# A change to a kernel

A Trainium2 kernel in raw Bass. Each change is traced through the code before it is run; then its result is given, and at the end why.

## The inputs

From the reference program:

~~~python
D_MODEL = 1024
BATCH = 1
SEQ = 256
DEPTH = 2
N_MIXERS = 4
EPS = 1e-6
MACARON_W = 0.5
D_FF = 2816
ROPE_BASE = 10000.0
REL_BUCKETS = 32
REL_MAX_DIST = 128
MLA_HEADS = 16
MLA_Q_RANK = 384
MLA_KV_RANK = 256
MLA_NOPE = 64
MLA_ROPE = 32
MLA_V = 64
MLA_Q_BLOCK = 128
RWKV_HEAD = 64
RWKV_HEADS = D_MODEL // RWKV_HEAD
RWKV_DECAY_LORA = 64
RWKV_A_LORA = 64
RWKV_GATE_LORA = 160
RWKV_GN_EPS = 64e-5
MOBA_HEADS = 16
MOBA_HEAD_DIM = D_MODEL // MOBA_HEADS
MOBA_BLOCK = 256
MOBA_TOPK = 3
MOBA_Q_CHUNK = 32
RET_HEADS = 4
RET_DK = D_MODEL // RET_HEADS
RET_DV = 2 * D_MODEL // RET_HEADS
RET_CHUNK = 128
RET_GN_EPS = 1e-5
DEPTH_2 = 1
CTX_LEN = 256
GRID_W = 64
MIX_WIDTH = D_MODEL
HY_WIDTH = MIX_WIDTH // 2
HG_WIDTH = MIX_WIDTH - HY_WIDTH
HG_HEADS = 4
HG_HEAD_DIM = HG_WIDTH // HG_HEADS
HY_ORDER = 2
HY_SHORT = 3
HY_BANDS = 16
HY_POS_DIM = 2 * HY_BANDS + 1
HY_FILTER_HIDDEN = 64
HY_DECAY_TARGET = 1e-2
HY_FAST_DECAY = 0.3
HY_SLOW_DECAY = 1.5
HY_WINDOW_SHIFT = 0.05
def setup_inputs(seed=0):
    out = dict(first_inputs(seed))
    for name, value in second_inputs(seed + 1).items():
        if name != "x":
            out[name + "_2"] = value
    return out
def setup_inputs(seed=0):
    import zlib
    import numpy as np
    out = dict(_drawn_inputs(seed))
    spreads = {}
    factors = {'mla_q_norm': 4.717,
     'rwkv_wd1': 4.492,
     'rwkv_wd2': 4.583,
     'rwkv_a0': 3.289,
     'rwkv_gn_b': 6.034,
     'ctx_2': 8.0,
     'c_ctx_2': 8.0,
     'norm1_g_2': 2.968,
     'hy_conv_b_2': 6.742,
     'hy_pos_b1_2': 3.593,
     'hy_freq1_2': 8.0,
     'hy_freq2_2': 8.0,
     'hy_norm_g_2': 4.83,
     'hg_lb_2': 6.098,
     'hg_norm_g_2': 6.924,
     'norm2_g_2': 5.123}
    for name, (base, spread) in spreads.items():
        noise = np.random.default_rng([zlib.crc32(name.encode()), seed]).standard_normal(out[name].shape)
        drawn = base * np.exp(spread * noise) if base else spread * noise
        out[name] = jnp.asarray(drawn.astype(out[name].dtype))
    for name, factor in factors.items():
        out[name] = (out[name] * factor).astype(out[name].dtype)
    return out
~~~

## The kernel

This version passes the check below. Parts that the changes do not touch are left out, as marked.

~~~python
from contextlib import ExitStack
import numpy as np
import concourse.bass as bass
from concourse import mybir
P = 128
D = 1024
KT = D // P
T = 256
TT = T // P
FF = 2816
FG = 256
NG = FF // FG
NFFN = 4
SLOT = 2048
NRING = 4
E_RING = 12
NADA = 4
EPS = 1e-6
HEADS = 16
NOPE, ROPE = 64, 32
QK = NOPE + ROPE
HD = 64
CH = 64
NCH = T // CH
GN_EPS = 64e-5
HYW = 512
HGH = 4
GRID = 64
NE = 16
CAP = 2 * T // NE
EFF = 2048
SEQ_MLA = 0
SEQ_RWKV = 12
SEQ_B2 = 32
SEQ_MOE = 52
PER_EXPERT = 24
ADA_FIRST = 2
N_MODS = 72 + 72 + 48
# ... lines 39 to 41 left out
ALU = mybir.AluOpType
ACT = mybir.ActivationFunctionType
AXX = mybir.AxisListType.X
def layout(sizes):
    at, out = 0, {}
    for name, n in sizes:
        out[name] = (at, n)
        at += n
    return out, at
VEC, NVEC = layout([
# ... lines 52 to 57 left out
NLEV = 7
CON, NCON = layout([
# ... lines 60 to 62 left out
BIG, NBIG = layout([
    ("cos", 2 * T), ("sin", 2 * T), ("sinq", 2 * T), ("cosq", 2 * P), ("inv", 4 * T),
])
WIN, NWIN = layout([("win", TT * 2 * HYW), ("zT", T)])
def shape_constants():
    con = np.zeros((P, NCON), np.float32)
    def put(name, a):
        o, n = CON[name]
        con[:, o:o + n] = np.asarray(a).reshape(P, n)
# ... lines 72 to 100 left out
    def put_big(name, a):
        o, n = BIG[name]
        big[:, o:o + n] = np.asarray(a).reshape(P, n)
# ... lines 104 to 111 left out
    def by_tile(a):
        return a.reshape(TT, P, -1).transpose(1, 0, 2)
# ... lines 114 to 122 left out
    first, last = np.log(1e-2) / 1.5, np.log(1e-2) / 0.3
# ... lines 124 to 138 left out
def cols(a):
    a = np.asarray(a).reshape(-1)
    return a.reshape(-1, P).T
def k_major(w):
    k = w.shape[0] // P
    return w.reshape(k, P, -1).transpose(1, 0, 2).reshape(P, -1)
def slots(w):
    n = -(-w.shape[1] // SLOT)
    out = np.zeros((P, n * SLOT), np.float32)
    out[:, :w.shape[1]] = w
    return out.reshape(P, n, SLOT).transpose(1, 0, 2)
# ... lines 150 to 152 left out
    def put(name, a):
        o, n = VEC[name]
        a = np.asarray(a)
        vec[:a.shape[0], o:o + n] = a
# ... lines 157 to 213 left out
def build(nc, a, out):
    with ExitStack() as ctx:
        def sb(name, n, dt=F32):
            return ctx.enter_context(nc.sbuf_tensor(name, [P, n], dt))
        sems = {}
        def sem(name):
            if name not in sems:
                sems[name] = ctx.enter_context(nc.semaphore(name))
            return sems[name]
# ... lines 223 to 237 left out
        ARENA = 32368
        arena = sb("arena", ARENA)
# ... lines 240 to 243 left out
        ps = ctx.enter_context(nc.psum_tensor("ps", [P, 8, 512], F32))
        def v(name, i=0, n=1):
            o, _ = VEC[name]
            return vec[:, o + i:o + i + n]
        def k(name, i=0, n=None):
            o, m = CON[name]
            return con[:, o + i:o + i + (m if n is None else n)]
        def ar(off, n):
            assert off + n <= ARENA, (off, n)
            return arena[:, off:off + n]
        def tiles(ap, b=T):
            return ap.rearrange("p (a b) -> p a b", b=b)
# ... lines 256 to 259 left out
        ident, ones, blk = k("ident"), k("ones"), k("blk")
        def slot(seq):
            s = seq % NRING
            return ring[:, s * SLOT:(s + 1) * SLOT]
        def ada_slot(j):
            return tiles(ar(ADA0 + j * SLOT, SLOT), D)
        def acc(m):
            return ps[:, 2 + m // 2, (m % 2) * T:(m % 2 + 1) * T]
        def half(bank, m):
            return ps[:, bank + m // 2, (m % 2) * T:(m % 2 + 1) * T]
        def norm_sums(i):
            return ps[:, 0 if i == 10 else 7, 0:T]
        def bc(ap, n):
            return ap.unsqueeze(2).to_broadcast([ap.shape[0], ap.shape[1], n])
        def bcm(ap, n):
            return ap.unsqueeze(1).to_broadcast([ap.shape[0], n, ap.shape[1]])
        m_c = tiles(ar(0, 6 * T))
# ... lines 277 to 321 left out
        def bigt(name, n):
            o, m = BIG[name]
            return big[:, o:o + m].rearrange("p (a b) -> p a b", b=n)
# ... lines 325 to 347 left out
        HY_CONV, HY_TURN, HY_FORWARD, HY_INVERSE, HY_NORM = 6, 10, (11, 14), (13, 16), 17
        e_h = tiles(ar(0, TT * D), D)
        e_aff = ar(2048, TT * NE).rearrange("p (t e) -> p t e", t=TT)
        e_rank = ar(2080, TT * NE).rearrange("p (t e) -> p t e", t=TT)
        e_tie = ar(2112, TT * NE).rearrange("p (t e) -> p t e", t=TT)
        e_row = ar(2144, T)
        e_st = ar(2400, 16)
        e_cmp = tiles(ar(8432, 8 * T))
        e_early = tiles(ar(2672, TT * T))
        e_sel = ar(3184, TT * NE * CAP).rearrange("p (t e c) -> p t e c", t=TT, c=CAP)
        e_rep = ar(4208, P)
        e_diag = tiles(ar(4336, TT * NE * P), P)
        e_back = tiles(ar(8432, NE * T))
        e_x = tiles(ar(12528, KT * NE * CAP), NE * CAP)
        e_four = ar(12528, 4 * TT * NE * CAP)
        e_xe = tiles(ar(16624, KT * CAP), CAP)
        e_s = ar(20976, 512)
        e_h2 = ar(21488, 512)
        e_hT = tiles(ar(22000, 512), P)
        e_y = ar(22512, 512)
        e_bk = ar(23024, T)
        o_row = e_h
        def e_slot(j):
            j %= E_RING
            if j < NRING:
                return slot(SEQ_MOE + j)
            return (ar(16880, SLOT), ar(16880 + SLOT, SLOT), *(ar(ARENA - n * SLOT, SLOT) for n in (4, 3, 2, 1)),
                    hT[:, :], sq[:, :])[j - NRING]
        CTX_AT = 4
        FILTER_AT, FILTER_STEPS = 3, 7
# ... lines 378 to 397 left out
        for s in range(16):
            what = "hy" if s < 6 else ("q", "i", "zf", "zb", "g")[(s - 6) // 2]
            B2_UNITS.append((s, what, False))
            if what in ("i", "zf", "zb"):
                B2_UNITS.append((s, what, True))
        B2_LAST = [max(u for u, unit in enumerate(B2_UNITS) if unit[0] == s) for s in range(16)]
        @block.sync
        def _(sp):
            head = 2 * P
            def start():
                for dst, src in ((xT[:, :], a["xT"]), (vec[:, :], a["vec"]), (con[:, 0:head], a["con"][:, 0:head])):
                    sp.dma_start(dst, src).then_inc(sem("start_landed"), 16)
            def tables():
                sp.dma_start(con[:, head:], a["con"][:, head:]).then_inc(sem("tables_landed"), 16)
                sp.dma_start(c_rows[:, D:], a["c_rows"][:, D:]).then_inc(sem("tables_landed"), 16)
            def ada_round(r, wait):
                for j in range(NADA):
                    if wait:
                        sp.wait_ge(sem("ada_used"), 4 * r - 3 + j)
                    sp.dma_start(ada_slot(j).rearrange("p a b -> p (a b)"), a["ada"][4 * r + j, :, :]) \
                        .then_inc(sem(f"ada_landed{j}"), 16)
            def ffn_group(t):
                sp.wait_ge(sem("gate_used"), t + 1)
                sp.dma_start(gate_w[:, :], a["ffn_gate"][t, :, :]).then_inc(sem("gate_landed"), 16)
                sp.wait_ge(sem("gate_up_ready"), 2 * t + 1)
                sp.dma_start(up_w[:, :], a["ffn_up"][t, :, :]).then_inc(sem("up_landed"), 16)
                sp.wait_ge(sem("down_used"), t + 1)
                sp.dma_start(down_w[:, :], a["ffn_down"][t, :, :]).then_inc(sem("down_landed"), 16)
            def ffn(n, lo=0, hi=NG):
                with sp.Fori(lo + NG * n, hi + NG * n) as t:
                    ffn_group(t)
                    if n < 2:
                        ada_round(t + ADA_FIRST, True)
            def load(seq):
                if seq >= NRING:
                    name, n = slot_done(seq - NRING)
                    sp.wait_ge(sem(name), n)
                sp.dma_start(slot(seq), a["ring_w"][seq, :, :]).then_inc(sem(f"ring_landed{seq % NRING}"), 16)
            def expert_load(e, j):
                dst = e_slot(j)
                if j < 8:
                    d = sp.dma_start(dst, a["w1"][8 * e + j, :, :])
                elif j < 16:
                    d = sp.dma_start(dst, a["w3"][8 * e + (j - 8), :, :])
                else:
                    d = sp.dma_start(tiles(dst, D), a["w2"][8 * e + (j - 16), :, :, :].rearrange("t p n -> p t n"))
                d.then_inc(sem(f"ring_landed{j % E_RING}"), 16)
# ... lines 445 to 480 left out
            with sp.Fori(0, NE - 1) as e:
                for j in range(E_RING, PER_EXPERT):
                    sp.wait_ge(sem("moe_slot"), PER_EXPERT * e + (j - E_RING + 1))
                    expert_load(e, j)
                for j in range(E_RING):
                    sp.wait_ge(sem("moe_slot"), PER_EXPERT * e + (PER_EXPERT - E_RING + j + 1))
                    expert_load(e + 1, j)
            for j in range(E_RING, PER_EXPERT):
                sp.wait_ge(sem("moe_slot"), PER_EXPERT * (NE - 1) + j - E_RING + 1)
                expert_load(NE - 1, j)
            sp.wait_ge(sem("row_ready"), 1)
# ... lines 492 to 494 left out
        def _(pe):
            mm, tr = nc.tensor.matmul, nc.tensor.transpose
            def landed(seq):
                pe.wait_ge(sem(f"ring_landed{seq % NRING}"), 16 * (seq // NRING + 1))
            def norm(i):
                for kt in range(KT):
                    pe.wait_ge(sem("squares"), 4 * i + kt // 2 + 1)
                    last = mm(norm_sums(i), ones, sq3[:, kt, :], start=kt == 0, stop=kt == KT - 1)
                last.then_inc(sem("norm_sum"), 1)
            def h_part(i, kt):
                pe.wait_ge(sem("h_ready"), KT * (i - 1) + kt + 1)
            def open_banks(b0, signals=()):
                for b in range(4):
                    mm_ = mm(ps[:, b0 + b, :], zeros[:, 0:P], zeros[:, :], start=True, stop=False, skip_group_check=True)
                    if b < len(signals):
                        mm_.then_inc(sem(signals[b]), 1)
# ... lines 511 to 550 left out
            def k_outer(out_of, seq0, rhs3, done):
                for kt in range(KT):
                    if kt % 2 == 0:
                        landed(seq0 + kt // 2)
                    for m in range(KT):
                        last = mm(out_of(m), slot(seq0 + kt // 2)[:, (kt % 2) * D + m * P:(kt % 2) * D + (m + 1) * P],
                                  rhs3[:, kt, :], start=(kt == 0 and m % 2 == 0), stop=kt == KT - 1,
                                  skip_group_check=True)
                    if kt % 2 == 1:
                        last.then_inc(sem(done), 1)
# ... lines 561 to 638 left out
            def heads(bank, lhs, rhs, start=True, stop=True):
                for kt in range(KT):
                    for r in (slice(0, 64), slice(64, 128)):
                        last = mm(ps[r, bank, kt * HD:(kt + 1) * HD], lhs[r, kt, :], rhs[r, :] if len(rhs.shape) == 2 else rhs[r, kt, :],
                                  start=start and (stop or kt == 0), stop=stop, skip_group_check=True)
                return last
            def blocks(bank, lhs, rhs, to=None):
                for kt in range(KT):
                    for q in range(4) if to is None else (0, 2):
                        r, i, j, o = (q, q % 2, q % 2, q) if to is None else (q, 1, 0, q + 1) if to == "below" else (q + 1, 0, 1, q)
                        r, o = slice(32 * r, 32 * r + 32), slice(32 * o, 32 * o + 32)
                        last = mm(ps[o, bank, kt * HD + 32 * j:kt * HD + 32 * j + 32], lhs[r, kt, 32 * i:32 * i + 32],
                                  rhs[r, kt, 32 * j:32 * j + 32], start=True, stop=True, skip_group_check=True)
                return last
            def rwkv():
# ... lines 654 to 729 left out
                for c in range(NCH + 1):
                    cut = slice(c * CH, (c + 1) * CH)
                    if c < NCH:
# ... lines 733 to 748 left out
                        if c < NCH - 1:
                            heads(4, c_bt[c], c_t[c], start=False).then_inc(sem("rw_ds"), 1)
                        heads(o, c_rb[c], c_t[c], start=False).then_inc(sem("rw_o"), 1)
                    if c > 0:
                        pe.wait_ge(sem("rw_yb"), c)
# ... lines 754 to 824 left out
            def hgrn():
# ... lines 826 to 840 left out
                def level(n, kk, qq):
                    for d in range(2):
                        for tt in range(TT):
                            for h in range(HGH):
                                last = mm(ps[:, 4 * (n % 2) + 2 * d + tt, h * P:(h + 1) * P],
                                          kk(d)[:, h, tt * P:(tt + 1) * P], qq(d)[:, h, tt * P:(tt + 1) * P],
                                          start=True, stop=True)
                    last.then_inc(sem("hg_level"), 1)
# ... lines 849 to 866 left out
                for h in range(HGH):
# ... lines 868 to 870 left out
                    for d in range(2):
# ... lines 872 to 874 left out
                        last = mm(o[:, (1 - d) * P:(2 - d) * P], g_v[:, d, e0], g_X[:, d, h, :],
                                  start=False, stop=d == 1, skip_group_check=True)
                last.then_inc(sem("hg_out"), 1)
                pe.wait_ge(sem("hg_os"), 2)
# ... lines 879 to 881 left out
            def hyena_turn():
                pe.wait_ge(sem("hy_conv"), 1)
                pe.wait_ge(sem("filter_done"), 2)
                h_part(8, KT - 1)
                for tt in range(TT):
                    for w in range(3):
                        for j in range(4):
                            last = tr(ps[:, 2 + 3 * tt + w, j * P:(j + 1) * P], y_c[:, 4 * w + j, tt * P:(tt + 1) * P], ident)
                        last.then_inc(sem("hy_turned"), 1)
            def hyena_forward(o):
                cos, sinq = bigt("cos", T), bigt("sinq", T)
                if o == 0:
                    pe.wait_ge(sem("hy_rows"), 6)
                else:
                    pe.wait_ge(sem("hy_z"), 1)
                for ft in range(2):
                    for b, table in ((2, cos), (4, sinq)):
                        for tt in range(TT):
                            u = y_t[:, tt, 0:HYW] if o == 0 else y_z[:, tt, :]
                            last = mm(ps[:, b + ft, :], table[:, tt, ft * P:(ft + 1) * P], u, start=tt == 0, stop=tt == 1)
                last.then_inc(sem("hy_u"), 1)
            def hyena_inverse(o):
                inv = bigt("inv", T)
                pe.wait_ge(sem("hy_y"), o + 1)
                for tt in range(TT):
                    for f in range(4):
                        y = y_cc[:, f, :] if f < 2 else y_ss[:, f - 2, :]
                        last = mm(ps[:, 6 + tt, :], inv[:, f, tt * P:(tt + 1) * P], y, start=f == 0, stop=f == 3)
                last.then_inc(sem("hy_v"), 1)
            def hyena_back():
                pe.wait_ge(sem("hy_normed"), 1)
                for m in range(4):
                    for tt in range(TT):
                        last = tr(ps[:, 2 + m, tt * P:(tt + 1) * P], y_m[:, tt, m * P:(m + 1) * P], ident)
                    last.then_inc(sem("hy_back"), 1)
            def b2_out():
                pe.wait_ge(sem("hy_mixed"), 4)
                pe.wait_ge(sem("hg_mixed"), 1)
                k_outer(acc, 48, mix3, "proj_slot")
            def routing():
                for tt in range(TT):
                    for kt in range(KT):
                        h_part(9, kt)
                        last = tr(ps[:, 2 * tt + kt // 4, (kt % 4) * P:(kt % 4 + 1) * P], h3[:, kt, tt * P:(tt + 1) * P], ident)
                last.then_inc(sem("e_turned"), 1)
                for tt in range(TT):
                    for kt in range(KT):
                        last = mm(ps[:, 4, tt * NE:(tt + 1) * NE], h3[:, kt, tt * P:(tt + 1) * P], v("rw", kt * NE, NE),
                                  start=kt == 0, stop=kt == KT - 1)
                last.then_inc(sem("e_turned"), 1)
                pe.wait_ge(sem("e_aff"), 2)
                for tt in range(TT):
                    last = tr(ps[0:NE, 5, tt * P:(tt + 1) * P], e_aff[:, tt, :], ident)
                last.then_inc(sem("e_aff_t"), 1)
                pe.wait_ge(sem("e_rows"), 3)
                for e in range(NE):
                    mm(half(0, e), ident[0:NE, e:e + 1].to_broadcast([NE, P]), e_row[0:NE, :], start=True, stop=True) \
                        .then_inc(sem("e_spread"), 1)
                pe.wait_ge(sem("e_select"), 1)
                rep = e_four.rearrange("p (t e c) -> p t e c", t=TT, c=P)
                for e in range(NE):
                    for tt in range(TT):
                        last = mm(half(0, e)[:, tt * P:(tt + 1) * P], rep[:, tt, e, :], e_diag[:, tt * NE + e, :],
                                  start=True, stop=True)
                    if e % 2:
                        last.then_inc(sem("e_backs"), 1)
                for kt in range(KT):
                    pe.wait_ge(sem("e_back"), kt + 1)
                    for tt in range(TT):
                        last = mm(ps[:, kt, :], e_h[:, tt, kt * P:(kt + 1) * P],
                                  e_sel[:, tt, :, :].rearrange("p e c -> p (e c)"), start=tt == 0, stop=tt == 1)
                    last.then_inc(sem("e_gathers"), 1)
                pe.wait_ge(sem("e_gather"), KT)
            def experts():
                open_banks(4)
                with pe.Fori(0, NE) as e:
                    def weights(j):
                        before = SEQ_MOE // NRING if j % E_RING < NRING else 0
                        pe.wait_ge(sem(f"ring_landed{j % E_RING}"), 16 * (PER_EXPERT // E_RING) * e
                                   + 16 * (before + j // E_RING + 1))
                        return e_slot(j)
                    pe.wait_ge(sem("moe_x"), e + 1)
                    for part in range(2):
                        for kt in range(KT):
                            w = weights(8 * part + kt)
                            for n in range(4):
                                last = mm(ps[32 * n:32 * n + 32, part, :], e_xe[:, kt, :], w[:, n * 512:(n + 1) * 512],
                                          start=kt == 0, stop=kt == KT - 1, skip_group_check=True)
                            last.then_inc(sem("moe_slot"), 1)
                    pe.wait_ge(sem("moe_h"), e + 1)
                    for i in range(4):
                        last = tr(ps[:, 2, i * P:(i + 1) * P], e_h2[:, i * P:(i + 1) * P], ident)
                    last.then_inc(sem("moe_turned"), 1)
                    pe.wait_ge(sem("moe_hT"), e + 1)
                    for j in range(8):
                        w = weights(16 + j)
                        for t2 in range(2):
                            n, i = (2 * j + t2) // 4, (2 * j + t2) % 4
                            for nn in range(2):
                                q = 64 * nn + 32 * t2
                                last = mm(ps[q:q + 32, 3, :], e_hT[:, i, 32 * n:32 * n + 32],
                                          w[:, t2 * D + nn * 512:t2 * D + (nn + 1) * 512],
                                          start=j == 0, stop=j == 7, skip_group_check=True)
                        last.then_inc(sem("moe_slot"), 1)
                    pe.wait_ge(sem("moe_y"), e + 1)
                    for i in range(4):
                        for nn in range(2):
                            r = slice(64 * nn, 64 * nn + 64)
                            last = mm(half(4, 4 * nn + i), e_y[r, i * P:(i + 1) * P], e_bk[r, :],
                                      start=False, stop=True, skip_group_check=True)
                    last.then_inc(sem("moe_o"), 1)
            pe.wait_ge(sem("zeros"), 1)
            open_banks(2, ("gate_used", "gate_up_ready", "down_used"))
            pe.wait_ge(sem("start_landed"), 48)
            norm(0)
            ffn(0, 1)
            norm(1)
            mla()
            norm(2)
            ffn(1, 3)
            norm(3)
# ... lines 1003 to 1019 left out
            for tt in range(TT):
                for kt in range(KT):
                    h_part(10, kt)
                    last = tr(ps[:, 2 * tt + kt // 4, (kt % 4) * P:(kt % 4 + 1) * P], h3[:, kt, tt * P:(tt + 1) * P], ident)
            last.then_inc(sem("row_turned"), 1)
        @block.scalar
        def _(act):
            f = nc.scalar.activation
            def copy(dst, src):
                return f(dst, src, ACT.Copy)
            def two(ap):
                return ap.rearrange("p b (h t) -> p (b h) t", t=T)
            n_root = [0]
            def root(buf):
                n_root[0] += 1
                act.wait_ge(sem("root_in"), n_root[0])
                f(buf, buf, ACT.Sqrt).then_inc(sem("root_out"), 1)
# ... lines 1037 to 1050 left out
            def modulated(i, ready, layer, s):
                at = 72 * layer + 24 * s
                norm(i, ready, shift=mods[:, at:at + 8])
            def ffn_group(t):
                for ft in range(2):
                    act.wait_ge(sem("gate_up_ready"), 2 * t + ft + 2)
                    f(sil3[:, ft, :], ps[:, ft, 0:T], ACT.Silu).then_inc(sem("silu_ready"), 1)
            def ffn(n, lo=0, hi=NG):
                with act.Fori(lo + NG * n, hi + NG * n) as t:
                    ffn_group(t)
            def mla():
# ... lines 1062 to 1092 left out
            def heads(bank):
                return tiles(ps[:, bank, :], HD)
# ... lines 1095 to 1214 left out
            def hyena_back():
                for m in range(4):
                    act.wait_ge(sem("hy_back"), m + 1)
                    f(mix3[:, m, :], ps[:, 2 + m, 0:T], ACT.Copy, scale=v("hy_norm_g", m)).then_inc(sem("hy_mixed"), 1)
            def routing():
                act.wait_ge(sem("e_turned"), 1)
                copy(e_h, ps[:, 0:4, :].rearrange("p (t b) c -> p t (b c)", t=TT)).then_inc(sem("e_rows"), 1)
                act.wait_ge(sem("e_aff"), 1)
                f(e_aff, e_aff, ACT.Exp).then_inc(sem("e_rows"), 1)
                act.wait_ge(sem("e_aff_t"), 1)
                copy(e_row[0:NE, :], ps[0:NE, 5, 0:T]).then_inc(sem("e_rows"), 1)
                for b in range(8):
                    act.wait_ge(sem("e_backs"), b + 1)
                    copy(e_back[:, 2 * b:2 * b + 2, :], ps[:, b, :].rearrange("p (h t) -> p h t", t=T)).then_inc(sem("e_back"), 1)
                for kt in range(KT):
                    act.wait_ge(sem("e_gathers"), kt + 1)
                    copy(e_x[:, kt, :], ps[:, kt, :]).then_inc(sem("e_gather"), 1)
            def experts():
                with act.Fori(0, NE) as e:
                    act.wait_ge(sem("moe_slot"), PER_EXPERT * e + 8)
                    f(e_s, ps[:, 0, :], ACT.Silu).then_inc(sem("moe_silu"), 1)
                    act.wait_ge(sem("moe_turned"), e + 1)
                    copy(e_hT, ps[:, 2, :].rearrange("p (i c) -> p i c", c=P)).then_inc(sem("moe_hT"), 1)
                    act.wait_ge(sem("moe_slot"), PER_EXPERT * e + PER_EXPERT)
                    copy(e_y, ps[:, 3, :]).then_inc(sem("moe_y"), 1)
            act.wait_ge(sem("c_landed"), 16)
            f(c_rows[:, 0:D], c_rows[:, 0:D], ACT.Silu).then_inc(sem("c_ready"), 1)
            act.wait_ge(sem("start_landed"), 48)
            modulated(0, None, 0, 0)
            ffn(0)
            act.wait_ge(sem("tables_landed"), 32)
            f(c_rows[:, D:], c_rows[:, D:], ACT.Silu).then_inc(sem("c_ready"), 1)
            modulated(1, 1, 0, 1)
            mla()
            modulated(2, 2, 0, 2)
# ... lines 1250 to 1272 left out
        def _(pool):
            nc.gpsimd.memset(zeros[:, :], 0.0).then_inc(sem("zeros"), 1)
            pool.wait_ge(sem("h_ready"), 5 * KT)
            for c in range(NCH):
                for buf in (c_t[c], c_tt[c]):
                    nc.gpsimd.tensor_copy(buf, bcm(k("i64"), KT)).then_inc(sem("rw_ident"), 1)
        @block.vector
        def _(dve):
            n_order = [0]
            def done(ins):
                n_order[0] += 1
                ins.then_inc(sem("dve_order"), 1)
                dve.wait_ge(sem("dve_order"), n_order[0])
            tt_, ts, stt, cp = (nc.vector.tensor_tensor, nc.vector.tensor_scalar, nc.vector.scalar_tensor_tensor,
                                nc.vector.tensor_copy)
            red = nc.vector.tensor_reduce
            def two(ap):
                return ap.rearrange("p b (h t) -> p (b h) t", t=T)
            n_root = [0]
            def inverse_root(ins, buf):
                n_root[0] += 1
                ins.then_inc(sem("root_in"), 1)
                dve.wait_ge(sem("root_out"), n_root[0])
                done(nc.vector.reciprocal(buf, buf))
            def norm(i, src, dst, scale, name="h_scaled"):
                dve.wait_ge(sem("norm_sum"), i + 1)
                inverse_root(ts(rstd[:, :], norm_sums(i), 1.0 / D, EPS, ALU.mult, ALU.add), rstd[:, :])
                for m in range(KT):
                    stt(out=dst[:, m, :], in0=src[:, m, :], scalar=scale[:, m:m + 1], in1=rstd[:, :], op0=ALU.mult, op1=ALU.mult) \
                        .then_inc(sem(name), 1)
            def scale_of(at, g, src=mods, to=0):
                done(stt(out=coef[:, to:to + 8], in0=src[:, at:at + 8], scalar=1.0, in1=g, op0=ALU.add, op1=ALU.mult))
            def gate_of(at, factor):
                done(ts(coef[:, 8:16], mods[:, at:at + 8], factor, None, ALU.mult))
            def residual(src=None):
                for m in range(KT):
                    stt(out=x3[:, m, :], in0=acc(m) if src is None else src(m), scalar=coef[:, 8 + m:9 + m],
                        in1=x3[:, m, :], op0=ALU.mult, op1=ALU.add).then_inc(sem("x_ready"), 1)
            def ada_round(r, row, context=False, junk=sq):
                def dot(w, which, col, out_at, buf, done_sem):
                    nc.vector.tensor_tensor_reduce(buf[:, out_at * D:(out_at + 1) * D], w, c_rows[:, which * D:(which + 1) * D],
                                                   1.0, 0.0, ALU.mult, ALU.add, dots[:, col:col + 1]).then_inc(sem(done_sem), 1)
# ... lines 1315 to 1327 left out
                dve.wait_ge(sem("ada_used"), 4 * r + 4)
                cp(mods[:, bass.ds(8 * r, 8)], dots[:, 0:8]).then_inc(sem("ada_kept"), 1)
                if context:
                    dve.wait_ge(sem("ada_context"), 9 * (r - 18) + 8)
                    cp(cmods[:, bass.ds(8 * (r - 18), 8)], dots[:, 8:16]).then_inc(sem("ada_context"), 1)
            def hidden(t):
                for ft in range(2):
                    dve.wait_ge(sem("silu_ready"), 2 * t + ft + 1)
                    tt_(hid3[:, ft, :], sil3[:, ft, :], ps[:, ft, T:2 * T], ALU.mult).then_inc(sem("hid_ready"), 1)
# ... lines 1337 to 1360 left out
            def ada_bias(lo, hi, kept):
                dve.wait_ge(sem("ada_kept"), kept)
                done(tt_(mods[:, lo:hi], mods[:, lo:hi], v("ada_b", lo, hi - lo), ALU.add))
            def mixed(n):
                dve.wait_ge(sem("proj_slot"), 4 * n + 4)
                residual()
            def mla():
# ... lines 1368 to 1380 left out
                done(tt_(m_k[64:96, 0, :], m_k[64:96, 0, :], m_rope[64:96, 0, :], ALU.add))
                cp(m_k[64:96, 1:HEADS, :], bcm(m_k[64:96, 0, :], HEADS - 1)).then_inc(sem("mla_k_rope"), 1)
                for b in range(8):
                    dve.wait_ge(sem("mla_q"), b + 1)
# ... lines 1385 to 1389 left out
                for i in range(4):
                    dve.wait_ge(sem("mla_kv"), 5 + i)
                    cp(m_v[:, i // 2, (i % 2) * 512:(i % 2 + 1) * 512], ps[:, 4 + i, :]).then_inc(sem("mla_v"), 1)
                def bank_of(b):
                    return 3 * (b % 2), m_st[:, 32 * (b % 2):32 * (b % 2) + 32]
                def maxima(b):
                    s, st = bank_of(b)
                    s0, s1 = ps[:, s, :].rearrange("p (h t) -> p h t", t=P), two(ps[:, s + 1:s + 3, :])
                    dve.wait_ge(sem("mla_scores"), b + 1)
                    done(tt_(s0, s0, bcm(k("causal"), 4), ALU.add))
                    done(tt_(s1[:, :, P:T], s1[:, :, P:T], bcm(k("causal"), 4), ALU.add))
                    done(red(st[:, 0:4], s0, AXX, ALU.max))
                    done(red(st[:, 4:8], s1, AXX, ALU.max))
                    ts(st[:, 8:16], st[:, 0:8], -(QK ** -0.5), None, ALU.mult).then_inc(sem("mla_max"), 1)
                maxima(0)
                for b in range(4):
# ... lines 1406 to 1410 left out
                    done(tt_(m_p0, m_p0, bc(st[:, 24:28], P), ALU.mult))
                    tt_(m_p1, m_p1, bc(st[:, 28:32], T), ALU.mult).then_inc(sem("mla_probs"), 1)
                    dve.wait_ge(sem("mla_turned"), b + 1)
                    cp(m_t1, ps[:, s, :].rearrange("p (h t) -> p h t", t=P)).then_inc(sem("mla_t1"), 1)
            def heads(bank):
                return tiles(ps[:, bank, :], HD)
            def rwkv():
# ... lines 1418 to 1474 left out
                for p, (name, left, right) in enumerate(c_first):
                    if right is not None:
                        for c in range(NCH):
# ... lines 1478 to 1480 left out
                            if name == "m":
                                nc.vector.copy_predicated(c_t[c], bcm(low[:, 0:HD], KT), src).then_inc(sem("rw_first_d"), 1)
                                dve.wait_ge(sem("rw_first_d"), n)
                                nc.vector.copy_predicated(c_tt[c], bcm(up[:, 0:HD], KT), c_ab[c]).then_inc(sem("rw_T"), 1)
                            else:
                                dst = {"ab": c_ab, "ak": c_ak, "rb": c_rb, "rk": c_rk}[name][c]
                                tt_(dst, src, bcm(k("before" if name in ("ab", "ak") else "upto"), KT), ALU.mult) \
                                    .then_inc(sem("rw_first_d"), 1)
                for lev in range(1, 6):
                    for c in range(NCH):
# ... lines 1491 to 1493 left out
                        if lev < 5:
                            nc.vector.copy_predicated(c_t[c], bcm(low[:, at], KT), heads(c))
                        nc.vector.copy_predicated(c_tt[c], bcm(up[:, at], KT), heads(4 + c)).then_inc(sem("rw_T"), 1)
                for c in range(NCH):
                    if c < NCH - 1:
                        dve.wait_ge(sem("rw_ds"), c + 1)
                        ds_ = heads(4)
                        if c > 0:
                            done(tt_(c_s, c_s, ds_, ALU.add))
                            ds_ = c_s
                        tt_(c_s, ds_, bc(r_dec[:, :, c], HD), ALU.mult).then_inc(sem("rw_S"), 1)
                    st, mid, square = c_st[c], c_tt[c], c_y[c]
                    dve.wait_ge(sem("rw_o"), c + 1)
# ... lines 1507 to 1511 left out
                    inverse_root(ts(st[:, 8:16], st[:, 8:16], 1.0 / HD, GN_EPS, ALU.mult, ALU.add), st[:, 8:16])
                    tt_(c_ab[c], mid, bc(st[:, 8:16], HD), ALU.mult).then_inc(sem("rw_yb"), 1)
                dve.wait_ge(sem("rw_y"), NCH)
                for m in range(KT):
# ... lines 1516 to 1556 left out
            def filter_sides(o):
                done(tt_(f_sum, f_h[:, :, 2 * o, :], f_h[:, :, 2 * o + 1, :], ALU.add))
                tt_(f_dif, f_h[:, :, 2 * o, :], f_h[:, :, 2 * o + 1, :], ALU.subtract).then_inc(sem("filter_sides"), 1)
            def filter_end(o):
                dve.wait_ge(sem("filter_freq"), o + 1)
                if o == 0:
                    filter_sides(1)
                rn, bias = f_rn[:, o, :], f_bias[:, o, :]
                tt_(f_A[o], ps[:, 2:4, :], bcm(rn, 2), ALU.mult)
                done(tt_(f_D[o], ps[:, 6, :], rn, ALU.mult))
                tt_(f_A[o], f_A[o], bcm(bias, 2), ALU.add)
                tt_(f_D[o], f_D[o], bias, ALU.add)
                tt_(f_B[o], ps[:, 4:6, :], bcm(rn, 2), ALU.mult).then_inc(sem("filter_done"), 1)
            def gates(f_, k_):
                for d in range(2):
                    for h in range(HGH):
                        i = 4 * d + h
                        last = ts(f_[:, d, h, :], f_[:, d, h, :], small[:, 200 + i:201 + i], small[:, 192 + i:193 + i],
                                  ALU.mult, ALU.add)
                done(last)
                done(ts(k_, f_, -1.0, 1.0, ALU.mult, ALU.add))
            def hgrn():
# ... lines 1579 to 1596 left out
                for lev in range(NLEV + 2):
# ... lines 1598 to 1603 left out
                            def cut(ap, side):
                                return ap.rearrange("p h (b s t) -> p (h b) s t", s=2, t=hb)[:, :, side, :]
# ... lines 1606 to 1621 left out
                    if lev <= NLEV:
                        dve.wait_ge(sem("hg_level"), lev + 1)
                        for d in range(2):
                            for tt in range(TT):
                                src = ps[:, 4 * (lev % 2) + 2 * d + tt, :].rearrange("p (h s) -> p h s", s=P)
                                if lev == 0:
                                    last = tt_(g_A[:, d, tt], src, bcm(ident, HGH), ALU.mult)
                                else:
                                    mask = k("up" if d == 0 else "low", (lev - 1) * P, P).bitcast(U32)
                                    last = nc.vector.copy_predicated(g_A[:, d, tt], bcm(mask, HGH), src)
                        last.then_inc(sem("hg_taken"), 1)
                dve.wait_ge(sem("hg_out"), 2)
# ... lines 1634 to 1637 left out
            def hyena():
# ... lines 1639 to 1659 left out
                        last = tt_(y_ss[:, ft, :], y_ss[:, ft, :], tmp, ALU.add)
                    last.then_inc(sem("hy_y"), 1)
                    dve.wait_ge(sem("hy_v"), o + 1)
                    for tt in range(TT):
                        last = tt_((y_m if o else y_z)[:, tt, :], ps[:, 6 + tt, :], y_t[:, tt, HYW * (o + 1):HYW * (o + 2)], ALU.mult)
                    last.then_inc(sem("hy_z"), 1)
                dve.wait_ge(sem("hy_square"), 2)
                inverse_root(ts(small[:, 208:210], small[:, 208:210], 1.0 / HYW, EPS, ALU.mult, ALU.add), small[:, 208:210])
                tt_(y_m, y_m, bc(small[:, 208:210], HYW), ALU.mult).then_inc(sem("hy_normed"), 1)
            def routing():
                dve.wait_ge(sem("e_turned"), 2)
                lg = ps[:, 4, 0:TT * NE].rearrange("p (t e) -> p t e", t=TT)
                done(red(e_st[:, 0:2], lg, AXX, ALU.max))
                tt_(e_aff, lg, bc(e_st[:, 0:2], NE), ALU.subtract).then_inc(sem("e_aff"), 1)
                dve.wait_ge(sem("e_rows"), 2)
                done(red(e_st[:, 2:4], e_aff, AXX, ALU.add))
                done(nc.vector.reciprocal(e_st[:, 4:6], e_st[:, 2:4]))
                tt_(e_aff, e_aff, bc(e_st[:, 4:6], NE), ALU.mult).then_inc(sem("e_aff"), 1)
                dve.wait_ge(sem("e_aff"), 2)
                unit = e_s[:, 0:T]
                done(nc.vector.memset(unit, 1.0))
                for tt in range(TT):
                    done(tt_(e_diag[:, tt * NE:(tt + 1) * NE, :], bcm(ident, NE), bc(e_aff[:, tt, :], P), ALU.mult))
                dve.wait_ge(sem("early_landed"), 16)
                before = n_order[0]
                for e in range(NE):
                    dve.wait_ge(sem("e_spread"), 2 * (e // 2) + 2)
                    if e >= 2:
                        dve.wait_ge(sem("dve_order"), before + e - 1)
                    for tt in range(TT):
                        cmp = e_cmp[:, 4 * (e % 2) + 2 * tt:4 * (e % 2) + 2 * tt + 2, :]
                        stt(out=cmp[:, 0, :], in0=half(0, e), scalar=e_aff[:, tt, e:e + 1], in1=unit, op0=ALU.is_gt,
                            op1=ALU.mult, accum_out=e_rank[:, tt, e:e + 1])
                        last = stt(out=cmp[:, 1, :], in0=half(0, e), scalar=e_aff[:, tt, e:e + 1], in1=e_early[:, tt, :],
                                   op0=ALU.is_equal, op1=ALU.mult, accum_out=e_tie[:, tt, e:e + 1])
                    last.then_inc(sem("dve_order"), 1)
                n_order[0] += NE
                dve.wait_ge(sem("dve_order"), n_order[0])
                done(tt_(e_rank, e_rank, e_tie, ALU.add))
                for tt in range(TT):
                    done(tt_(e_sel[:, tt], bcm(k("iota"), NE), bc(e_rank[:, tt, :], CAP), ALU.is_equal))
                rep = e_four.rearrange("p (t e r c) -> p (t e) r c", t=TT, r=4, c=CAP)
                flat = e_sel.rearrange("p t e c -> p (t e) c")
                for r in range(4):
                    last = cp(rep[:, :, r, :], flat)
                last.then_inc(sem("e_select"), 1)
                dve.wait_ge(sem("e_gather"), KT)
            def experts():
                def tokens(at):
                    cp(e_xe, e_x[:, :, at]).then_inc(sem("moe_x"), 1)
                back = e_back.rearrange("p a b -> p (a b)")
                def gated(e):
                    dve.wait_ge(sem("moe_slot"), PER_EXPERT * e + 8)
                    cp(e_bk, back[:, bass.ds(T * e, T)])
                    dve.wait_ge(sem("moe_slot"), PER_EXPERT * e + 16)
                    dve.wait_ge(sem("moe_silu"), e + 1)
                    tt_(e_h2, e_s, ps[:, 1, :], ALU.mult).then_inc(sem("moe_h"), 1)
                tokens(slice(0, CAP))
                with dve.Fori(0, NE - 1) as e:
                    gated(e)
                    tokens(bass.ds(CAP * e + CAP, CAP))
                gated(NE - 1)
            def site(layer, s):
                return 72 * layer + 24 * s
            def modulated(i, layer, s, factor):
                at = site(layer, s)
                scale_of(at + 8, v("norm_g", 8 * (3 * layer + s), 8))
                norm(i, x3, h3, coef[:, 0:8])
# ... lines 1728 to 1732 left out
            modulated(0, 0, 0, 0.5)
            with dve.Fori(0, NG - 1) as g:
                hidden(g)
                ada_round(g + ADA_FIRST, 0)
# ... lines 1737 to 1785 left out
INPUTS = ("con", "big", "win", "earlier", "vec", "xT", "ctxT", "c_rows", "ada", "ffn_gate", "ffn_up", "ffn_down",
          "ring_w", "w1", "w3", "w2", "pos_w", "hy_bias")
def kernel(**inputs):
# ... lines 1789 to 1793 left out
    for name in INPUTS:
        arrays[f"in_{name}"] = np.ascontiguousarray(laid[name])
        args[name] = nc.dram_tensor(f"in_{name}", arrays[f"in_{name}"].shape, F32, kind="ExternalInput").ap()
    out = nc.dram_tensor("out_0", (T, D), F32, kind="ExternalOutput").ap()
# ... lines 1798 to 1801 left out
~~~

## The check

Each version is built for the chip and then run in the instruction-level simulator with its race detector on. The run must end, and the outputs must be finite and agree with the reference within bounds. A version can fail by a data race, a semaphore race, a deadlock, NaN or inf, wrong values, a read of memory that it has not written, or a refusal by the build. The simulator fills memory that was never written with NaN and refuses most reads of bytes that still belong to an earlier tile.

## Change 1, to the kernel above

~~~diff
--- before.py
+++ after.py
@@ -359,7 +359,7 @@
         e_diag = tiles(ar(4336, TT * NE * P), P)
         e_back = tiles(ar(8432, NE * T))
         e_x = tiles(ar(12528, KT * NE * CAP), NE * CAP)
-        e_four = ar(12528, 4 * TT * NE * CAP)
+        e_four = [ar(off, TT * NE // 2 * P).rearrange("p (t e r c) -> p t e r c", t=TT, e=NE // 2, c=CAP) for off in (10480, 0)]
         e_xe = tiles(ar(16624, KT * CAP), CAP)
         e_s = ar(20976, 512)
         e_h2 = ar(21488, 512)
@@ -938,23 +938,25 @@
                     mm(half(0, e), ident[0:NE, e:e + 1].to_broadcast([NE, P]), e_row[0:NE, :], start=True, stop=True) \
                         .then_inc(sem("e_spread"), 1)
                 pe.wait_ge(sem("e_select"), 1)
-                rep = e_four.rearrange("p (t e c) -> p t e c", t=TT, c=P)
-                for e in range(NE):
-                    for tt in range(TT):
-                        last = mm(half(0, e)[:, tt * P:(tt + 1) * P], rep[:, tt, e, :], e_diag[:, tt * NE + e, :],
-                                  start=True, stop=True)
-                    if e % 2:
-                        last.then_inc(sem("e_backs"), 1)
                 for kt in range(KT):
-                    pe.wait_ge(sem("e_back"), kt + 1)
                     for tt in range(TT):
                         last = mm(ps[:, kt, :], e_h[:, tt, kt * P:(kt + 1) * P],
                                   e_sel[:, tt, :, :].rearrange("p e c -> p (e c)"), start=tt == 0, stop=tt == 1)
                     last.then_inc(sem("e_gathers"), 1)
-                pe.wait_ge(sem("e_gather"), KT)
+            def way_back():
+                pe.wait_ge(sem("e_select"), 1 + 2 * P // CAP)
+                for e in range(NE):
+                    if e % 2 == 0 and e >= 4:
+                        pe.wait_ge(sem("e_back"), e // 2 - 1)
+                    for tt in range(TT):
+                        last = mm(half(2, e % 4)[:, tt * P:(tt + 1) * P],
+                                  e_four[e // (NE // 2)][:, tt, e % (NE // 2), :, :].rearrange("p r c -> p (r c)"),
+                                  e_diag[:, tt * NE + e, :], start=True, stop=True)
+                    if e % 2:
+                        last.then_inc(sem("e_backs"), 1)
+                pe.wait_ge(sem("e_back"), NE // 2)
             def experts():
-                open_banks(4)
-                with pe.Fori(0, NE) as e:
+                def expert(e, first=False):
                     def weights(j):
                         before = SEQ_MOE // NRING if j % E_RING < NRING else 0
                         pe.wait_ge(sem(f"ring_landed{j % E_RING}"), 16 * (PER_EXPERT // E_RING) * e
@@ -968,6 +970,9 @@
                                 last = mm(ps[32 * n:32 * n + 32, part, :], e_xe[:, kt, :], w[:, n * 512:(n + 1) * 512],
                                           start=kt == 0, stop=kt == KT - 1, skip_group_check=True)
                             last.then_inc(sem("moe_slot"), 1)
+                    if first:
+                        open_banks(4)
+                        way_back()
                     pe.wait_ge(sem("moe_h"), e + 1)
                     for i in range(4):
                         last = tr(ps[:, 2, i * P:(i + 1) * P], e_h2[:, i * P:(i + 1) * P], ident)
@@ -984,12 +989,17 @@
                                           start=j == 0, stop=j == 7, skip_group_check=True)
                         last.then_inc(sem("moe_slot"), 1)
                     pe.wait_ge(sem("moe_y"), e + 1)
+                    if first:
+                        pe.wait_ge(sem("e_back"), NE // 2 + 1)
                     for i in range(4):
                         for nn in range(2):
                             r = slice(64 * nn, 64 * nn + 64)
                             last = mm(half(4, 4 * nn + i), e_y[r, i * P:(i + 1) * P], e_bk[r, :],
                                       start=False, stop=True, skip_group_check=True)
                     last.then_inc(sem("moe_o"), 1)
+                expert(0, first=True)
+                with pe.Fori(1, NE) as e:
+                    expert(e)
             pe.wait_ge(sem("zeros"), 1)
             open_banks(2, ("gate_used", "gate_up_ready", "down_used"))
             pe.wait_ge(sem("start_landed"), 48)
@@ -1223,20 +1233,25 @@
                 f(e_aff, e_aff, ACT.Exp).then_inc(sem("e_rows"), 1)
                 act.wait_ge(sem("e_aff_t"), 1)
                 copy(e_row[0:NE, :], ps[0:NE, 5, 0:T]).then_inc(sem("e_rows"), 1)
-                for b in range(8):
-                    act.wait_ge(sem("e_backs"), b + 1)
-                    copy(e_back[:, 2 * b:2 * b + 2, :], ps[:, b, :].rearrange("p (h t) -> p h t", t=T)).then_inc(sem("e_back"), 1)
                 for kt in range(KT):
                     act.wait_ge(sem("e_gathers"), kt + 1)
                     copy(e_x[:, kt, :], ps[:, kt, :]).then_inc(sem("e_gather"), 1)
             def experts():
-                with act.Fori(0, NE) as e:
+                def expert(e, first=False):
                     act.wait_ge(sem("moe_slot"), PER_EXPERT * e + 8)
                     f(e_s, ps[:, 0, :], ACT.Silu).then_inc(sem("moe_silu"), 1)
+                    if first:
+                        for b in range(NE // 2):
+                            act.wait_ge(sem("e_backs"), b + 1)
+                            copy(e_back[:, 2 * b:2 * b + 2, :], ps[:, 2 + b % 2, :].rearrange("p (h t) -> p h t", t=T)) \
+                                .then_inc(sem("e_back"), 1)
                     act.wait_ge(sem("moe_turned"), e + 1)
                     copy(e_hT, ps[:, 2, :].rearrange("p (i c) -> p i c", c=P)).then_inc(sem("moe_hT"), 1)
                     act.wait_ge(sem("moe_slot"), PER_EXPERT * e + PER_EXPERT)
                     copy(e_y, ps[:, 3, :]).then_inc(sem("moe_y"), 1)
+                expert(0, first=True)
+                with act.Fori(1, NE) as e:
+                    expert(e)
             act.wait_ge(sem("c_landed"), 16)
             f(c_rows[:, 0:D], c_rows[:, 0:D], ACT.Silu).then_inc(sem("c_ready"), 1)
             act.wait_ge(sem("start_landed"), 48)
@@ -1666,6 +1681,10 @@
                 dve.wait_ge(sem("hy_square"), 2)
                 inverse_root(ts(small[:, 208:210], small[:, 208:210], 1.0 / HYW, EPS, ALU.mult, ALU.add), small[:, 208:210])
                 tt_(y_m, y_m, bc(small[:, 208:210], HYW), ALU.mult).then_inc(sem("hy_normed"), 1)
+            def four_times(half_):
+                for r in range(P // CAP):
+                    cp(e_four[half_][:, :, :, r, :], e_sel[:, :, half_ * NE // 2:(half_ + 1) * NE // 2, :]) \
+                        .then_inc(sem("e_select"), 1)
             def routing():
                 dve.wait_ge(sem("e_turned"), 2)
                 lg = ps[:, 4, 0:TT * NE].rearrange("p (t e) -> p t e", t=TT)
@@ -1678,8 +1697,6 @@
                 dve.wait_ge(sem("e_aff"), 2)
                 unit = e_s[:, 0:T]
                 done(nc.vector.memset(unit, 1.0))
-                for tt in range(TT):
-                    done(tt_(e_diag[:, tt * NE:(tt + 1) * NE, :], bcm(ident, NE), bc(e_aff[:, tt, :], P), ALU.mult))
                 dve.wait_ge(sem("early_landed"), 16)
                 before = n_order[0]
                 for e in range(NE):
@@ -1697,12 +1714,12 @@
                 dve.wait_ge(sem("dve_order"), n_order[0])
                 done(tt_(e_rank, e_rank, e_tie, ALU.add))
                 for tt in range(TT):
-                    done(tt_(e_sel[:, tt], bcm(k("iota"), NE), bc(e_rank[:, tt, :], CAP), ALU.is_equal))
-                rep = e_four.rearrange("p (t e r c) -> p (t e) r c", t=TT, r=4, c=CAP)
-                flat = e_sel.rearrange("p t e c -> p (t e) c")
-                for r in range(4):
-                    last = cp(rep[:, :, r, :], flat)
+                    last = tt_(e_sel[:, tt], bcm(k("iota"), NE), bc(e_rank[:, tt, :], CAP), ALU.is_equal)
                 last.then_inc(sem("e_select"), 1)
+                for tt in range(TT):
+                    tt_(e_diag[:, tt * NE:(tt + 1) * NE, :], bcm(ident, NE), bc(e_aff[:, tt, :], P), ALU.mult)
+                dve.wait_ge(sem("e_select"), 1)
+                four_times(0)
                 dve.wait_ge(sem("e_gather"), KT)
             def experts():
                 def tokens(at):
@@ -1715,7 +1732,14 @@
                     dve.wait_ge(sem("moe_silu"), e + 1)
                     tt_(e_h2, e_s, ps[:, 1, :], ALU.mult).then_inc(sem("moe_h"), 1)
                 tokens(slice(0, CAP))
-                with dve.Fori(0, NE - 1) as e:
+                four_times(1)
+                dve.wait_ge(sem("moe_slot"), 16)
+                dve.wait_ge(sem("moe_silu"), 1)
+                tt_(e_h2, e_s, ps[:, 1, :], ALU.mult).then_inc(sem("moe_h"), 1)
+                tokens(slice(CAP, 2 * CAP))
+                dve.wait_ge(sem("e_back"), NE // 2)
+                cp(e_bk, back[:, 0:T]).then_inc(sem("e_back"), 1)
+                with dve.Fori(1, NE - 1) as e:
                     gated(e)
                     tokens(bass.ds(CAP * e + CAP, CAP))
                 gated(NE - 1)
~~~

### Trace

**Step 1. Hunks in order.**
- `e_four` becomes two views of 2048 columns, at arena offsets 10480 and 0, each `[P, t=2, e=8, r=4, c=32]`.
- PE `routing`: the way-back matmuls, the `e_back` waits and the final `e_gather` wait leave. The gathers stay, on banks 0-7.
- PE `way_back` is new: it waits `e_select` 9, writes banks 2-3, increments `e_backs` and waits `e_back`.
- PE `experts`: expert 0 is unrolled with `open_banks(4)`, `way_back()` and a wait for `e_back` 9; `Fori(1, NE)` follows.
- ACT: the `e_back` copies move from `routing` into expert 0, after the Silu, reading bank `2 + b % 2`.
- DVE: `four_times` is new; the `e_diag` build moves after `e_sel`; expert 0 is written out with its `e_bk` copy last.

**Step 2. Map of the arena.** `e_h` is 0-2048, `e_sel` 3184-4208, `e_diag` 4336-8432, `e_cmp` 8432-10480, `e_back` 8432-12528, `e_x` 12528-16624, `e_xe` 16624-16880. One half of `e_four` holds 2·8·128 = 2048 columns. Half 0 is therefore 10480-12528, exactly `e_back` rows 8..15, and starts where `e_cmp` ends. Half 1 is exactly `e_h`. Nothing leaves the arena. Shapes: `cp(e_four[h][:, :, :, r, :], e_sel[:, :, 8h:8h+8, :])` is [128,2,8,32] on both sides, a partition dimension and three free ones, in SBUF, and legal for a VectorE copy.

**Step 3. Can half 0 be overwritten by `e_back` before PE reads it?** ACT writes rows 2b, 2b+1. For b = 0..3 these end at 10480. For b = 4, rows 8 and 9, ACT waits `e_backs` 5, which PE gives with the matmul of e = 9. The reads of half 0 are e = 0..7, earlier in PE order; the Trainium skill's TensorE page states that matmuls start and complete in program order. The reads are finished.

**Step 4. Can half 1 overwrite `e_h` while the gathers read it?** `four_times(1)` follows `dve.wait_ge(sem("e_gather"), KT)`. ACT's eighth `e_gather` follows `e_gathers` 8, the last gather matmul. All reads of `e_h` precede. `o_row`, the same bytes, is used only at the end.

**Step 5. `e_select` by hand.** The `last = tt_(e_sel[:, tt], ...)` for tt = 1 gives 1. `four_times(0)` takes it to 5, `four_times(1)` to 9. PE's wait is 1 + 2·128//32 = 9. The gathers need only 1. Is `e_sel` for tt = 0 complete when the tt = 1 operation signals? VectorE is strict FIFO, and its page says the next operation does not start until the pipe drains, though visibility needs a semaphore. The tt = 1 operation's completion follows that of tt = 0, and DVE itself executes `dve.wait_ge(sem("e_select"), 1)` before reading `e_sel`. The two `e_diag` operations precede the copies in the same queue, so the value 9 covers them too. They read `e_aff`, waited at `e_aff` 2. `e_rank` is closed by `done`.

**Step 6. Removed waits: PSUM banks in the gathers.** PE formerly waited `e_back` before bank kt. Now bank kt was last written by the `e_spread` matmuls and last read by the rank operations. `dve.wait_ge(sem("dve_order"), n_order[0])` comes before `e_select` 1, so every DVE read has ended. ACT's earlier reads of banks 0-3 and 5 are behind `e_rows` 3, which PE waits. The gathers are free to write.

**Step 7. Removed `e_gather` wait on PE.** Could expert 0 write bank 0 while ACT still copies it to `e_x`? PE waits `moe_x` 1, given by `tokens(slice(0, CAP))`, which follows DVE's wait for `e_gather` 8. That covers banks 0-7, hence `open_banks(4)` and banks 2-3 as well. ACT also writes `e_x` without the old `e_four` lying there; no reader of the old copy remains.

**Step 8. Way back, banks and counts.** `half(2, e % 4)`: e = 0,1 is bank 2, e = 2,3 bank 3. ACT copy b = 0 waits `e_backs` 1, reads bank 2 and gives `e_back` 1. At e = 4 PE waits 4//2-1 = 1 before bank 2 is rewritten; e = 6 waits 2, for bank 3; e = 14 waits 6, which covers b = 5 in bank 3. The closing wait for 8 holds the transposes into bank 2. Banks 4-7, opened before, are untouched, so the `first_mm` clears in banks 2-3 do not reach the open accumulation. DVE meanwhile reads bank 1 and ACT's Silu bank 0: other banks. The old product `rep` × `e_diag` is unchanged, since (r c) gives the same 128 columns.

**Step 9. Does anything wait in a circle?** DVE issues `tokens`, then `four_times(1)`, before waiting `moe_slot` 16. PE gives 16 after the gate and up matmuls, then needs `e_select` 9, already on its way. ACT needs `moe_slot` 8, then `e_backs` 1..8, then `moe_turned` 1. DVE gives `moe_h` before it waits `e_back` 8, so PE's `moe_h` wait after `way_back` is met. DVE then copies `e_bk` and gives `e_back` 9; PE waits 9 after `moe_y` 1. ACT reaches `e_y` without needing 9. No circle.

**Step 10. `e_back` has two incrementing engines. Can a wait be met by the wrong one?** DVE increments only after it has seen 8, all from ACT. Every PE wait up to 8 therefore counts ACT copies alone, and 9 can only include DVE's. The increments are ordered with one another.

**Step 11. Expert hand-over.** `tokens(slice(CAP, 2 * CAP))` overwrites `e_xe` after `moe_slot` 16, PE's last read of it. Is `e_bk` overwritten early in expert 1? `gated(1)` waits `moe_slot` 32; those increments follow expert 0's output matmuls on PE. The loops: DVE handles 0 by hand, 1..14 in `Fori(1, NE - 1)`, then 15; tokens run to column 512. PE and ACT do 0 and 1..15. `e_s`, first `unit`, is written by Silu only after the rank operations, through `e_select` and `moe_x`. Ring waits at e = 0 evaluate to the same numbers as in the loop.

**Step 12. Left-out lines.** The sync engine's first expert loads and the code around `routing` are not printed; the printed slots (16880-20976, 24176 upward, `ring`, `hT`, `sq`) miss both new views.

**Step 13. Weighing.** No fault was found. The riskiest new access is half 0 of `e_four` inside `e_back`, closed by `act.wait_ge(sem("e_backs"), b + 1)` at b = 4; next is half 1 over `e_h`, closed by the DVE wait for `e_gather` 8. What remains is a hidden wait on one of the moved semaphores. The forecast is that the version passes.

Verdict before the run: it passes the check (chance of passing: 90 in 100).

### Result

The version passed the check.

## Why change 1 passed

A near version failed with a data race:

~~~text
RaceCondition: Single-core race (core 0)
READ(arena) without proper synchronization with prior op WRITE(arena) which is DVE instruction #1286, but this READ is only synchronized with DVE instructions through #1285.
Prior Instruction I-8887 : DVE TensorTensor wait:S[dve_order]>=235 out=[dt.float32@arena_set+3184:[[32368, 128], [1, 512]]] in=[dt.float32@con_set+3296:[[3840, 128], [0, 16], [1, 32]], dt.float32@arena_set+2080:[[32368, 128], [1, 16], [0, 32]]] op=AluOpType.is_equal 
Current Instruction I-8891 : DVE TensorCopy out=[dt.float32@arena_set+10480:[[32368, 128], [128, 16], [1, 32]]] in=[dt.float32@arena_set+3184:[[32368, 128], [512, 2], [1, 256]]]  update:S[e_select]++1
~~~

From that version to this one:

~~~diff
--- before.py
+++ after.py
@@ -1719,4 +1719,5 @@
                 for tt in range(TT):
                     tt_(e_diag[:, tt * NE:(tt + 1) * NE, :], bcm(ident, NE), bc(e_aff[:, tt, :], P), ALU.mult)
+                dve.wait_ge(sem("e_select"), 1)
                 four_times(0)
                 dve.wait_ge(sem("e_gather"), KT)
~~~

The version holds most narrowly where DVE re-reads its own result. `last = tt_(e_sel[:, tt], ...)` writes `e_sel` for both tt. Only the tt = 1 write carries `e_select`; the `done` that used to follow each write is gone. `four_times(0)` then copies `e_sel`, and `dve.wait_ge(sem("e_select"), 1)` stands before it.

The near version lacks that line only. Its message names I-8887, the TensorTensor `is_equal` into arena 3184 with 512 columns (`e_sel`, tt = 0), and I-8891, the first TensorCopy from 3184 to 10480, half 0 of `e_four`. DVE had waited through #1285 and the write is #1286. The two `e_diag` operations between them supply no wait.

The rule comes from the message and the Trainium skill alike: the VectorE page says that the drain does not make a same-engine read-after-write safe, and that a semaphore does. The passing kernel before the change had `done(tt_(e_sel[:, tt], ...))`, which waited `dve_order`. A wait on the tt = 1 write covers tt = 0 as well, since the checker counts a queue as a prefix ("through #1285").

The other re-uses also close: half 1 over `e_h` by `dve.wait_ge(sem("e_gather"), KT)`, and half 0 under `e_back` by `act.wait_ge(sem("e_backs"), b + 1)`.

On a chip. No chip run of this version is shown, and a pass in the simulator leaves that open.

The trace in hindsight. The forecast was right. Step 5 decided it: it quotes `dve.wait_ge(sem("e_select"), 1)` as the line before the read, and the near run shows that line to be needed. Step 13 nevertheless ranks half 0 inside `e_back` as riskiest; no run shows that place failing.

Recounted: `e_select` 1 + 4 + 4 = 9; half 0 spans 10480-12528; e = 14 waits `e_back` 6, covering b = 5 in bank 3; `gated(1)` waits `moe_slot` 32.

Step 5's drain sentence omits the page's qualification that an operation not held starts earlier, but the wait carries the argument. Step 12 leaves the sync engine's unprinted loads open; the pass settles them for the simulator only.

To carry over. When a change replaces a per-instruction completion wait on VectorE with one signal on the last write, check that VectorE itself waits on that signal, or on that of a later VectorE compute instruction, or on one that another engine gives after waiting on either, or executes an explicit drain, before its next instruction that reads those bytes; its queue order does not suffice.
